# A change to a kernel

A Trainium2 kernel in Tile. Each change is traced through the code before it is run; then its result is given, and at the end why.

## The inputs

From the reference program:

~~~python
D_MODEL = 1024
BATCH = 1
SEQ = 256
DEPTH = 1
CHUNK = 64
CONV_DIM = D_MODEL
CONV_WIDTH = 31
GLA_HEADS = 4
GLA_DK = D_MODEL // 2
GLA_DV = D_MODEL
GLA_HK = GLA_DK // GLA_HEADS
GLA_HV = GLA_DV // GLA_HEADS
GATE_RANK = 16
GATE_TAU = 16.0
N_GROUPS = 8
EXPERTS_PER_GROUP = 8
N_EXPERTS = N_GROUPS * EXPERTS_PER_GROUP
TOP_K = 2
D_EXPERT = D_MODEL // 2
MOE_BLOCK = 128
LN_EPS = 1e-5
RMS_EPS = 1e-6
DEEPNORM_ALPHA = (2.0 * DEPTH) ** 0.25
DEEPNORM_BETA = (8.0 * DEPTH) ** -0.25
IN_SPLITS = (CONV_DIM, CONV_DIM, GLA_DK, GLA_DK, GLA_DV, GLA_DV, GATE_RANK, D_MODEL, D_MODEL)
D_IN_PROJ = sum(IN_SPLITS)
PLE_DIM = 256
EPS = 1e-6
LRU_WIDTH = 1024
LRU_BLOCKS = 8
LRU_BLOCK = LRU_WIDTH // LRU_BLOCKS
LRU_CONV = 4
LRU_C = 8.0
N_HEADS = 8
HEAD_DIM = 128
N_KV_HEADS = 2
GROUP = N_HEADS // N_KV_HEADS
ATTN_WIDTH = N_HEADS * HEAD_DIM
KV_WIDTH = N_KV_HEADS * HEAD_DIM
IDX_HEADS = 8
IDX_DIM = 64
TOPK_MAX = 256
Q_BLOCK = 128
N_BUCKETS = 32
MAX_DISTANCE = 128
D_FF = 3072
def setup_inputs(seed=0):
    out = dict(first_inputs(seed))
    for name, value in second_inputs(seed + 1).items():
        if name != "x":
            out[name + "_2"] = value
    return out
def setup_inputs(seed=0):
    import zlib
    import numpy as np
    out = dict(_drawn_inputs(seed))
    spreads = {}
    factors = {'b_in': 3.885,
     'conv_b': 3.681,
     'conv_ln_g': 2.86,
     'conv_ln_b': 5.34,
     'b_conv_out': 4.132,
     'b_gate_up': 3.554,
     'gla_norm_g': 3.708,
     'b_router_group': 6.873,
     'b_router_expert': 7.423,
     'lru_conv_b_2': 4.165,
     'lru_ba_2': 64.0,
     'lru_bx_2': 43.147,
     'q_norm_2': 8.0,
     'k_norm_2': 8.0,
     'ffn_conv_b_2': 8.0,
     'ple_norm_2': 7.568}
    for name, (base, spread) in spreads.items():
        noise = np.random.default_rng([zlib.crc32(name.encode()), seed]).standard_normal(out[name].shape)
        drawn = base * np.exp(spread * noise) if base else spread * noise
        out[name] = __import__('jax').numpy.asarray(drawn.astype(out[name].dtype))
    for name, factor in factors.items():
        out[name] = (out[name] * factor).astype(out[name].dtype)
    return out
~~~

## The kernel

This version passes the check below. Parts that the changes do not touch are left out, as marked.

~~~python
import math
from contextlib import ExitStack
import numpy as np
import concourse.bass as bass
import concourse.tile as tile
from concourse import mybir
F32 = mybir.dt.float32
F32R = mybir.dt.float32r
I32 = mybir.dt.int32
U32 = mybir.dt.uint32
AF = mybir.ActivationFunctionType
ALU = mybir.AluOpType
AX = mybir.AxisListType
PSUM = bass.MemoryType.PSUM
T = 256
D = 1024
P = 128
KC = D // P
# ... lines 19 to 23 left out
N_EXP = 64
CAP = 32
# ... lines 26 to 84 left out
def layout(inp):
# ... lines 86 to 88 left out
    out["x"] = np.ascontiguousarray(x.reshape(NT, P, D).transpose(1, 0, 2)).reshape(P, NT * D)
    out["xT"] = np.ascontiguousarray(x.T.reshape(KC, P, T).transpose(1, 0, 2)).reshape(P, KC * T)
# ... lines 91 to 103 left out
    out["wsm"] = np.ascontiguousarray(wf.reshape(KC, P, -1).transpose(1, 0, 2)).reshape(P, -1)
# ... lines 105 to 109 left out
    wm = np.empty((N_EXP, 6, P, 2, 1024), np.float32)
    wm[:, 0:4, :, :, 0:512] = g["w1"][0].reshape(N_EXP, 4, 2, P, 512).transpose(0, 1, 3, 2, 4)
    wm[:, 0:4, :, :, 512:1024] = g["w3"][0].reshape(N_EXP, 4, 2, P, 512).transpose(0, 1, 3, 2, 4)
    wm[:, 4:6] = g["w2"][0].reshape(N_EXP, 4, P, 2, 512).transpose(0, 3, 2, 1, 4).reshape(N_EXP, 2, P, 2, 1024)
    out["wm"] = wm.reshape(N_EXP, 6, P, 2048)
# ... lines 115 to 125 left out
    out["wsm2"] = np.ascontiguousarray(w.reshape(KC, P, -1).transpose(1, 0, 2)).reshape(P, -1)
# ... lines 127 to 129 left out
    wp = g["w_ple_proj_2"][0].reshape(2, P, 2, 512).transpose(2, 1, 0, 3).reshape(2, P, D)
# ... lines 131 to 154 left out
class Builder:
    def __init__(self, tc, I, ctx, probe=None):
        self.tc, self.nc, self.I = tc, tc.nc, I
# ... lines 158 to 161 left out
        self.after, self.ready = None, []
        pool = lambda **k: ctx.enter_context(tc.tile_pool(**k))
        self.cpool = pool(name="cpool", bufs=1)
        self.ring = pool(name="ring", bufs=N_RING[0])
# ... lines 166 to 171 left out
        self.x1 = self.cpool.tile([P, NT, D], F32, tag="x1", name="x1")
        self.pa, self.pb = pool(name="pa", bufs=1), pool(name="pb", bufs=1)
        self.gain = self.cpool.tile([P, D], F32, tag="gain", name="gain")
# ... lines 175 to 177 left out
    def t(self, pool, shape, tag, dt=F32, bufs=None):
        kw = {} if bufs is None else {"bufs": bufs}
        return pool.tile(shape, dt, tag=tag, name=self.nm(tag), **kw)
# ... lines 181 to 295 left out
    def setup(self):
        nc, I = self.nc, self.I
# ... lines 298 to 300 left out
        self.xt = self.t(self.ring, [P, KC, T], "w")
        for h in range(2):
            hs = slice(4 * h, 4 * h + 4)
            nc.sync.dma_start(self.xt[:, hs, :], I["xT"].rearrange("p (k t) -> p k t", k=KC)[:, hs, :])
# ... lines 305 to 308 left out
        self.wsm = self.t(cp, [P, KC, 88], "wsm")
        self.rel = self.t(cp, [32, 8], "rel")
        nc.sync.dma_start(self.wsm, I["wsm"].rearrange("p (k c) -> p k c", k=KC))
# ... lines 312 to 317 left out
    def block1(self):
        nc, I, tc = self.nc, self.I, self.tc
        self.W, self.wi = I["w1"], 0
        ident = self.c("ident")
        with ExitStack() as es:
# ... lines 323 to 340 left out
            xh, xl = s8([P, KC, T], F32R), s8([P, KC, T], F32R)
# ... lines 342 to 357 left out
            def dec0():
                ps = self.ps()
                for k in range(KC):
                    nc.tensor.matmul(ps[:16, :T], self.wsm[:, k, 0:16], xtv[:, k, :], start=(k == 0), stop=(k == KC - 1))
# ... lines 362 to 388 left out
            acc = self.t(self.pa, [P, 8, T], "w")
# ... lines 390 to 398 left out
            pa = {}
            def ev_g(j, o):
                sg = e2([P, 2, T])
                for i in range(2):
                    m = 2 * j + i
                    nc.scalar.activation(sg[:, i, :], o[:, i, :], AF.Sigmoid, bias=self.v("b_g", m))
                    nc.vector.scalar_tensor_tensor(u[:, m, :], pa[j][:, i, :], self.v("b_a", m), sg[:, i, :], ALU.add, ALU.mult)
                self.bg += [lambda m=m, k=k: tap(m, k) for k in reversed(range(CW)) for m in (2 * j, 2 * j + 1)]
            for i in range(4):
                self.proj_T(1, xh, xl, pa.__setitem__, i)
# ... lines 409 to 519 left out
            self.early.append(self.load(I["wm"][0, 5], self.pa))
# ... lines 521 to 525 left out
            ln = self.t(s, [P, 2 * D], "w")
            for i, n in enumerate(("ln1_g", "ln1_b")):
                o, w = ROW[n]
                nc.sync.dma_start(ln[:, i * D:(i + 1) * D], I["row"][0:1, o:o + w].to_broadcast([P, w]))
# ... lines 530 to 537 left out
            def rbias0():
                ps = self.ps()
                for k in range(KC):
# ... lines 541 to 551 left out
            self.ln1 = st, ln[:, 0:D], ln[:, D:2 * D]
    def conv_norm(self, acc, s8, q4, g4, zs):
# ... lines 554 to 557 left out
        def n1():
# ... lines 559 to 561 left out
            nc.scalar.mul(mean, ps[:, :T], 1.0 / D)
# ... lines 563 to 572 left out
        def n3():
            for t in range(NT):
                rs = self.t(self.small, [P, 1], "crs")
                self.rpow(rs, pv[t][:, 0:1], 1.0 / D, LN_EPS)
# ... lines 577 to 591 left out
    def route(self, q, al, pool):
# ... lines 593 to 602 left out
        x1T = self.t(pool, [P, KC, T], "w")
# ... lines 604 to 608 left out
        for t in range(NT):
# ... lines 610 to 619 left out
            for k in range(KC):
                nc.tensor.matmul(ps[:, :72], x1T[:, k, ts], self.wsm[:, k, 16:88], start=(k == 0), stop=(k == KC - 1))
# ... lines 622 to 669 left out
        rk = self.rk
# ... lines 671 to 674 left out
        nc.vector.scalar_tensor_tensor(rk, ps[:, 0:128].rearrange("p (t e) -> p t e", t=NT), 1.0, ind, ALU.add, ALU.mult)
        nc.vector.tensor_scalar(rk, rk, -1.0, None, ALU.add)
# ... lines 677 to 688 left out
        for t in range(NT):
            spread(self.wt[:, t, :], e1, t)
# ... lines 691 to 695 left out
        self.probe("rk", rk)
        self.probe("wt", self.wt)
        return cnt
    def gather(self, G, xg, ne):
        nc = self.nc
        n = ne * CAP
        for k in range(KC):
# ... lines 703 to 706 left out
            eng(xg[:, k, :n], ps[:, :n])
    def expert(self, wts, xg, c0, ys, r0, q, last=False):
        nc = self.nc
        pa = self.ps()
        for k in range(KC):
            w = wts[k // 2][:, (k % 2) * 1024:(k % 2 + 1) * 1024]
            for j in range(4):
                nc.tensor.matmul(pa[j * 32:(j + 1) * 32, :256], xg[:, k, c0:c0 + CAP], w[:, j * 256:(j + 1) * 256],
                                 start=(k == 0), stop=(k == KC - 1), tile_position=(0, j * 32), skip_group_check=True)
        h = self.t(q, [64, 256], "h")
        nc.scalar.activation(h, pa[0:64, :256], AF.Silu)
        nc.vector.tensor_tensor(h, h, pa[64:128, :256], ALU.mult)
        pt = self.ps()
        for i in range(2):
            nc.tensor.transpose(pt[:, i * 64:(i + 1) * 64], h[:, i * P:(i + 1) * P], self.c("ident")[0:64, 0:64])
        hT = self.t(q, [P, 2, 2, CAP], "hT")
        nc.vector.tensor_copy(hT, pt[:, 0:128].rearrange("p (i a c) -> p i a c", i=2, a=2))
        for c in range(2):
            py = self.ps()
            for k in range(4):
                w = wts[4 + c][:, k * 512:(k + 1) * 512]
                for j in range(4):
                    nc.tensor.matmul(py[j * 32:(j + 1) * 32, :P], hT[:, k % 2, k // 2, :], w[:, j * P:(j + 1) * P],
                                     start=(k == 0), stop=(k == 3), tile_position=(0, j * 32), skip_group_check=True)
            if last:
                eng = nc.scalar.copy if c else nc.vector.tensor_copy
                eng(ys[:, c * P:(c + 1) * P], py[:, :P])
                continue
            for j in range(4):
                eng = nc.scalar.copy if j % 2 else nc.vector.tensor_copy
                eng(ys[r0:r0 + CAP, c * 512 + j * P:c * 512 + (j + 1) * P], py[j * 32:(j + 1) * 32, :P])
    def combine(self, WT, ys, rows=P):
        for t in range(NT):
            for c in range(2):
                self.nc.tensor.matmul(self.acc[t][c], WT[:rows, t * P:(t + 1) * P], ys[:rows, c * 512:(c + 1) * 512],
                                      start=False, stop=True, skip_group_check=True)
    def moe(self):
        nc, tc = self.nc, self.tc
        wm = self.I["wm"]
        with ExitStack() as es:
            es.enter_context(self.moe_ctx)
            pool = lambda **k: es.enter_context(tc.tile_pool(side="right", **k))
            q = pool(name="mq", bufs=2)
            s = pool(name="ms", bufs=1)
            self.rk = self.t(s, [P, NT, 64], "rk", bufs=1)
            self.wt = self.t(s, [P, NT, 64], "wt", bufs=1)
            r3 = es.enter_context(ExitStack())
            ring3 = r3.enter_context(tc.tile_pool(name="ring3", bufs=N_RING[2], side="right"))
            cnt = self.route(self.t(s, [P, D], "ys"), self.t(s, [P, NT, 4 * CAP], "W"), ring3)
            rk, wt = self.rk, self.wt
            iota = self.c("iota")
            turn = [self.s1, self.pb, self.s1, self.s1, self.g8, self.pa] + [self.ring2] * N_RING[1] + [self.g8] * 3 \
                + [self.s1] * 2 + [self.ring] * N_RING[0] + [ring3] * N_RING[2]
            self.nl = 6
            def load(src):
                if self.early:
                    return self.early.pop(0)
                pool = turn[self.nl % len(turn)]
                self.nl += 1
                return load(src) if pool is self.pb and self.rb is not None else self.load(src, pool)
            self.rb = None
            for g in range(16):
                gs = slice(g * 4, (g + 1) * 4)
                G = self.t(s, [P, NT, 4 * CAP], "G")
                W = self.t(s, [P, NT, 4 * CAP], "W")
                for t in range(NT):
                    Gv = G[:, t].rearrange("p (e c) -> p e c", c=CAP)
                    nc.vector.tensor_tensor(
                        Gv, iota[:, 0:CAP].rearrange("p (o c) -> p o c", o=1).to_broadcast([P, 4, CAP]),
                        rk[:, t, gs].rearrange("p (e o) -> p e o", o=1).to_broadcast([P, 4, CAP]), ALU.is_equal)
                    nc.vector.tensor_tensor(
                        W[:, t].rearrange("p (e c) -> p e c", c=CAP), Gv,
                        wt[:, t, gs].rearrange("p (e o) -> p e o", o=1).to_broadcast([P, 4, CAP]), ALU.mult)
                xg = self.t(s, [P, KC, 4 * CAP], "xg")
                self.gather(G, xg, 4)
                ps = self.ps()
                for t in range(NT):
                    nc.tensor.transpose(ps[:, t * P:(t + 1) * P], W[:, t, :], self.c("ident"))
                WT = self.t(s, [P, T], "WT")
                nc.scalar.copy(WT, ps[:, :T])
# ... lines 787 to 792 stand in the diff
                        lg, lb = lgb[:, 0:D], lgb[:, D:]
                        rows = self.spread_row(lg, "ln2_g") + self.spread_row(lb, "ln2_b")
                    if e == 62:
                        for f in rows:
                            f()
                    self.expert(wts, xg, i * CAP, ys, i * CAP, q)
                    if e == 1:
                        tabs = self.moe_rest_tables(cnt, s)
                    if e == E_BIAS:
                        self.rb = self.t(self.pb, [P, 8, T], "w")
# ... lines 803 to 810 stand in the diff
                for c in range(2):
                    self.ln_stats(st, t, c, self.acc[t][c])
            ss = self.t(self.small, [P, NT, 2], "rss")
            for t in range(NT):
                self.norm_end(self.x1[:, t, :], self.norm_gain(st, t, self.acc[t], self.x1[:, t, :], lg)[0], lb)
                for c in range(2):
                    self.sq_half(ss, t, c)
            self.probe("x2", self.x1)
            r3.close()
            return ss
    def moe_rest_tables(self, cnt, s):
        nc = self.nc
        f = lambda tag: self.t(s, [P, 64], tag, bufs=1)
        st, en = f("nbs"), f("nbe")
        w = self.t(s, [P, NT, 4 * CAP], "W")
        nb, tmp = w[:, 0, 0:64], w[:, 1, 0:64]
        nc.vector.tensor_scalar(nb, cnt, float(CAP), None, ALU.is_gt)
        for m in range(2, T // CAP):
            nc.vector.tensor_scalar(tmp, cnt, float(CAP * m), None, ALU.is_gt)
            nc.vector.tensor_tensor(nb, nb, tmp, ALU.add)
        nc.vector.tensor_tensor_scan(en, self.ones[:, 0:64], nb, 0.0, ALU.mult, ALU.add)
        nc.vector.tensor_tensor(st, en, nb, ALU.subtract)
        tot = self.t(s, [P, 1], "ntot", I32, bufs=1)
        nc.vector.tensor_copy(tot, en[:, 63:64])
        jc = self.t(s, [P, 1], "jc", bufs=1)
        nc.vector.memset(jc, 0.0)
        return st, en, tot, jc
    def moe_rest(self, tabs, rk, wt, s, q):
        nc, tc = self.nc, self.tc
        st, en, tot, jc = tabs
        iota = self.c("iota")
        total = nc.values_load(tot[0:1, 0:1], min_val=0, max_val=N_BLK)
        with tc.If(total > 0):
            with tc.For_i(0, total, 1):
                S = self.t(s, [P, 64], "rS", bufs=1)
                a = self.t(s, [P, 64], "ra", bufs=1)
                nc.vector.tensor_scalar(S, st, jc, None, ALU.is_le)
                nc.vector.tensor_scalar(a, en, jc, None, ALU.is_gt)
                nc.vector.tensor_tensor(S, S, a, ALU.mult)
                ef = self.t(s, [P, 2], "ref", bufs=1)
                ei = self.t(s, [P, 1], "rei", I32, bufs=1)
                nc.vector.tensor_tensor(a, S, iota, ALU.mult)
                nc.vector.tensor_reduce(ef[:, 0:1], a, AX.X, ALU.add)
                nc.vector.tensor_copy(ei, ef[:, 0:1])
                nc.vector.tensor_scalar(a, st, jc, -1.0, ALU.subtract, ALU.mult)
                nc.vector.scalar_tensor_tensor(a, a, 1.0, S, ALU.add, ALU.mult)
                nc.vector.tensor_reduce(ef[:, 1:2], a, AX.X, ALU.add)
                nc.vector.tensor_scalar(ef[:, 1:2], ef[:, 1:2], float(CAP), None, ALU.mult)
                G = self.t(s, [P, NT, CAP], "rG", bufs=1)
                Wr = self.t(s, [P, NT, CAP], "rW", bufs=1)
                rw = self.t(s, [P, NT, 2], "rrw", bufs=1)
                for t in range(NT):
                    for i, src in enumerate((rk, wt)):
                        nc.vector.tensor_tensor(a, S, src[:, t, :], ALU.mult)
                        nc.vector.tensor_reduce(rw[:, t, i:i + 1], a, AX.X, ALU.add)
                    nc.vector.tensor_tensor(rw[:, t, 0:1], rw[:, t, 0:1], ef[:, 1:2], ALU.subtract)
                    nc.vector.tensor_scalar(G[:, t, :], iota[:, 0:CAP], rw[:, t, 0:1], None, ALU.is_equal)
                    nc.vector.tensor_scalar(Wr[:, t, :], G[:, t, :], rw[:, t, 1:2], None, ALU.mult)
                nc.vector.tensor_scalar(jc, jc, 1.0, None, ALU.add)
                e = nc.sync.value_load(ei[0:1, 0:1], min_val=0, max_val=N_EXP - 1)
                wts = [self.load(self.I["wm"][bass.ds(e, 1), j].rearrange("o p c -> (o p) c"), self.s1 if j < 2 else self.g8)
                       for j in range(6)]
                xg = self.t(s, [P, KC, 4 * CAP], "xg")
                self.gather(G, xg, 1)
                ps = self.ps()
                for t in range(NT):
                    nc.tensor.transpose(ps[0:CAP, t * P:(t + 1) * P], Wr[:, t, :], self.c("ident"))
                tail = self.t(self.pa, [P, 2048], "w")
                ys, WT = tail[:, 0:D], tail[:, D:D + T]
                nc.vector.tensor_copy(WT[0:CAP, :], ps[0:CAP, :T])
                self.expert(wts, xg, 0, ys, 0, q)
                self.combine(WT, ys, CAP)
    def early_bias(self, j0, n, rel):
        nc = self.nc
        o, _ = CON["buck"]
        ps = self.ps()
        for i in range(n):
            j = j0 + i
            x = 127 - j if j < 128 else 127 + 128 - (j - 128)
            nc.tensor.matmul(ps[:, i * 8:(i + 1) * 8], self.con[0:32, o + x:o + x + P], rel, start=True, stop=True)
        nc.vector.tensor_copy(self.rb[:, :, j0:j0 + n], ps[:, :n * 8].rearrange("p (j h) -> p h j", h=8))
    def sq_half(self, ss, t, c):
        j = self.ps()
        self.nc.scalar.activation(j, self.x1[:, t, c * 512:(c + 1) * 512], AF.Square, scale=D ** -0.5, accum_out=ss[:, t, c:c + 1])
    def rms_T(self, ss, s8, q):
        nc = self.nc
        hi, lo = s8([P, KC, T], F32R), s8([P, KC, T], F32R)
        rs = self.t(self.small, [P, NT], "rrs")
        for t in range(NT):
            m = self.t(self.small, [P, 1], "rms")
            nc.vector.tensor_scalar(m, ss[:, t, 0:1], ss[:, t, 1:2], RMS_EPS, ALU.add, ALU.add)
            nc.gpsimd.tensor_tensor(rs[:, t:t + 1], m, self.mhalf[:, :1], ALU.pow)
        for t in range(NT):
            xs = self.t(q, [P, D], "q", bufs=self.nq)
            for b in range(2):
                bs = slice(b * 512, (b + 1) * 512)
                nc.vector.scalar_tensor_tensor(xs[:, bs], self.x1[:, t, bs], rs[:, t:t + 1], self.gain[:, bs], ALU.mult, ALU.mult)
                ps = self.ps()
                for i in range(4):
                    f = 4 * b + i
                    nc.tensor.transpose(ps[:, i * P:(i + 1) * P], xs[:, f * P:(f + 1) * P], self.c("ident"))
                r = self.split_psum(hi[:, 4 * b:4 * b + 4, t * P:(t + 1) * P], lo[:, 4 * b:4 * b + 4, t * P:(t + 1) * P],
                                ps.rearrange("p (i t) -> p i t", i=4))
        return hi, lo, r
    def softplus_neg(self, out, lam):
        nc = self.nc
        f = lambda tag: self.t(self.small, [P, 8], tag)
        a, e, y, y2, z = f("sp1"), f("sp2"), f("sp3"), f("sp4"), f("sp5")
        nc.scalar.activation(a, lam, AF.Abs)
        nc.scalar.activation(e, a, AF.Exp, scale=-1.0)
        nc.vector.tensor_scalar(y, e, 2.0, None, ALU.add)
        nc.vector.reciprocal(y, y)
        nc.vector.tensor_tensor(y, y, e, ALU.mult)
        nc.vector.tensor_tensor(y2, y, y, ALU.mult)
        nc.vector.memset(z, 1.0 / 19.0)
        for k in (17, 15, 13, 11, 9, 7, 5, 3, 1):
            nc.vector.tensor_tensor(z, z, y2, ALU.mult)
            nc.vector.tensor_scalar(z, z, 1.0 / k, None, ALU.add)
        nc.vector.scalar_tensor_tensor(z, z, 2.0, y, ALU.mult, ALU.mult)
        nc.vector.tensor_scalar(a, lam, -1.0, 0.0, ALU.mult, ALU.max)
        nc.vector.tensor_tensor(out, z, a, ALU.add)
    def ple(self, c):
        nc = self.nc
        w = self.t(self.ring, [P, 2048], "w")
        nc.sync.dma_start(w[:, 0:1536], self.I["wpp"][c])
        pss = []
        for t in range(NT):
            pss.append(self.ps())
            for k in range(2):
                nc.tensor.matmul(pss[t], w[:, D + k * T + t * P:D + k * T + (t + 1) * P], w[:, k * 512:(k + 1) * 512],
                                 start=(k == 0), stop=(k == 1))
        return pss
    def block2(self, out, ss):
        nc, I, tc = self.nc, self.I, self.tc
        self.W, self.wi = I["w2"], 0
        x = self.x1
        ident = self.c("ident")
        def q4(shape, dt=F32):
            return self.t(qp, shape, "q", dt)
        with ExitStack() as es:
            self.hl = es.enter_context(tc.tile_pool(name="hl2", bufs=3))
            s = es.enter_context(tc.tile_pool(name="s2", bufs=6))
            inner = es.enter_context(ExitStack())
            qp = inner.enter_context(tc.tile_pool(name="q2", bufs=7))
            self.nq = 7
            def s8(shape, dt=F32):
                return self.t(s, shape, "s", dt)
            c8 = self.t(self.small, [P, 8], "c8", bufs=1)
            self.softplus_neg(c8, self.v("lam", 0, 8))
            nc8 = self.t(self.small, [P, 8], "nc8", bufs=1)
            nc.vector.tensor_scalar(nc8, c8, -8.0, None, ALU.mult)
            nc.vector.tensor_scalar(c8, c8, 8.0, None, ALU.mult)
# ... lines 963 to 965 left out
            at = inner.enter_context(tc.tile_pool(name="at", bufs=1))
# ... lines 967 to 1041 left out
            qT = self.t(self.pa, [P, 8, T], "w")
# ... lines 1043 to 1061 left out
            wsm2 = self.t(self.ring, [P, KC, 72], "w")
            nc.sync.dma_start(wsm2, I["wsm2"].rearrange("p (k c) -> p k c", k=KC))
            wsh, wsl = self.split(wsm2, [P, KC, 72], self.hl)
            kiT = self.t(at, [P, T], "kiT")
            ps = self.ps()
            for k in range(KC):
                nc.tensor.matmul(ps[0:72, :T], wsh[:, k, :], xh[:, k, :], start=(k == 0), stop=False)
                nc.tensor.matmul(ps[0:72, :T], wsh[:, k, :], xl[:, k, :], start=False, stop=False)
                nc.tensor.matmul(ps[0:72, :T], wsl[:, k, :], xh[:, k, :], start=False, stop=(k == KC - 1))
# ... lines 1071 to 1214 left out
            pp = self.t(self.pa, [P, NT, D], "w")
# ... lines 1216 to 1270 left out
def kernel(**inputs):
# ... lines 1272 to 1275 left out
    arrays, I = {}, {}
    for name, a in lay.items():
        arrays[f"in_{name}_dram"] = a
        I[name] = nc.dram_tensor(f"in_{name}_dram", a.shape, mybir.dt.from_np(a.dtype), kind="ExternalInput").ap()
    out = nc.dram_tensor("out_0_dram", (1, T, D), F32, kind="ExternalOutput").ap()
# ... lines 1281 to 1288 left out
~~~

## The check

Each version is built for the chip and then run in the instruction-level simulator with its race detector on. The run must end, and the outputs must be finite and agree with the reference within bounds. A version can fail by a data race, a semaphore race, a deadlock, NaN or inf, wrong values, a read of memory that it has not written, or a refusal by the build. The simulator fills memory that was never written with NaN and refuses most reads of bytes that still belong to an earlier tile. Tile gives a tile its slot at its first write; tiles of one tag take their slots in the order in which the code first writes them, while other ready work may be reordered; a deadlock over slots is found when the kernel is built.

## Change 1, to the kernel above

~~~diff
--- before.py
+++ after.py
@@ -787,6 +787,8 @@
                 ys = self.t(s, [P, D], "ys")
                 for i in range(4):
                     e = 4 * g + i
+                    if e == N_EXP - 1:
+                        self.moe_rest(tabs, rk, wt, s, q)
                     wts = [load(wm[e, j]) for j in range(6)]
                     if e == 60:
                         lgb = self.t(ring3, [P, 2048], "w")
@@ -803,8 +805,6 @@
                     j = N_BIAS * (e - E_BIAS)
                     if 0 <= j < T:
                         self.early_bias(j, min(N_BIAS, T - j), self.rel)
-                if g == 15:
-                    self.moe_rest(tabs, rk, wt, s, q)
                 self.combine(WT, ys)
             st = self.t(self.small, [P, NT, 2, 6], "bst", bufs=1)
             for t in range(NT):
~~~

### Trace

1. The hunks.
- Hunk 1 adds `if e == N_EXP - 1: self.moe_rest(tabs, rk, wt, s, q)` ahead of `wts = [load(...)]` for expert 63. It touches the tags of `moe_rest`: pool `s` (`ms`, `bufs=1`) tags "rS", "ra", "ref", "rei", "rG", "rW", "rrw", "xg"; pool `q` tags "h", "hT"; weight slots in `self.s1`, `self.g8`; `self.pa` tag "w"; `self.ps()` banks; `self.acc`.
- Hunk 2 removes the same call from after the expert loop of `g == 15`, just before `self.combine(WT, ys)`.

2. Position. `N_EXP - 1` = 63 = 4·15 + 3, so the call comes at g = 15, i = 3. Groups 0 to 14 emit the same code as before. In group 15 the old order was experts 60, 61, 62, 63, `moe_rest`, `combine`. The new order is experts 60, 61, 62, `moe_rest`, loads for 63, expert 63, `combine`. `tabs` is set at `e == 1`, so the name exists at e = 63.

3. Tiles of pool `s` that live across the call. For g = 15 the outer code makes "G", "W", "xg", "WT", "ys".
- G and W: last read by `self.gather(G, xg, 4)` and the transposes of `W[:, t, :]`, both before the expert loop. `moe_rest` uses "rG" and "rW", separate tags.
- WT and ys: read by `self.combine(WT, ys)` after the call in both versions. `moe_rest` avoids those tags with `tail = self.t(self.pa, [P, 2048], "w")` and `ys, WT = tail[:, 0:D], tail[:, D:D + T]`. These two names do not clash.
- xg is left, taken in step 4.

4. The tag "xg". The outer tile is `xg = self.t(s, [P, KC, 4 * CAP], "xg")`, shape [128, 8, 128], in `s = pool(name="ms", bufs=1)`, with no `bufs` argument: one slot. It is written by `eng(xg[:, k, :n], ps[:, :n])` with n = 128. Its readers are the matmuls `xg[:, k, c0:c0 + CAP]` with c0 = i·32: columns 0:32 for expert 60, 32:64 for 61, 64:96 for 62, 96:128 for 63.
Inside the `For_i` body of `moe_rest` stands the same line, `xg = self.t(s, [P, KC, 4 * CAP], "xg")`, then `self.gather(G, xg, 1)`, which writes columns 0:32 of the new tile. Same pool, same tag, same single slot.

5. Does the outer tile still have readers when the inner one needs the slot? In the old order all four experts preceded the call, so the outer tile was released after the matmuls of expert 63 and the inner tile took the slot. In the new order `self.expert(wts, xg, i * CAP, ys, i * CAP, q)` for e = 63 follows the call and uses the Python name `xg` of `moe`, which still denotes the outer tile. Its 32 matmuls (8 k × 4 j) read columns 96:128. The release of the outer tile depends on them. The first write of the inner tile needs the slot and so waits for that release.

6. Can expert 63 run ahead of the block and free the slot? The inner write sits in `with tc.If(total > 0):` around `with tc.For_i(0, total, 1):`. A Tile `If` block is scheduled as one unit, with no outside instruction interleaved, and expert 63 is traced after it. Further ties between the two through shared slots depend on the lines that define `self.ps()`, `self.load` and `N_RING`, which are left out. With the block standing at its traced place, the chain is: inner "xg" write waits for the outer release; the release waits for the expert 63 matmuls; those come after the block ends; the block cannot end without the inner write. That is a cycle over the slot. It does not depend on the run-time value of `total`, since slots are assigned at build.

7. Disjoint columns (0:32 against 96:128) do not help: a slot is handed over per tile, not per column range.

8. Remaining places.
- Weight loads: `moe_rest` calls `self.load` directly and leaves `self.nl` untouched, so expert 63 gets the same pools from `turn`. Its loads are now traced after the block, when the weights of expert 62 have had their last read; no weight tile of expert 63 is held across the block.
- `self.pa` "w": `tail` follows whichever earlier weight tile held the slot, from expert 62 or before, with all readers traced earlier.
- `q` tags "h", "hT": `bufs=2`, each tile is consumed inside its own `expert` call.
- `lgb` from `ring3` (e = 60, filled at e = 62): `moe_rest` takes nothing from `ring3`.
- `self.acc`: `combine` uses `start=False`; the rest blocks accumulate before the combine of group 15, as before.

9. Weighing. One fault stands, the single-slot "xg" held by the outer tile across a block that must write a new tile of that tag. It is structural, independent of data and timing, and met at build, ahead of any read of stale bytes in simulation. The forecast is a deadlock over the "xg" slot, found when the kernel is built.

Verdict before the run: it deadlocks (chance of passing: 4 in 100).

### Result

The version deadlocked.

~~~text
DeadlockException: Deadlock detected!
Tile xg_1320_10059 (needed by I-9993, BassTileConditionalBlock from kernel.py::843) is waiting for a slot of tag 'xg' of pool 'ms' (bufs=1); all of that tag's slots are held by xg_1254_9640.
Tile w_1385_10423 (needed by I-10424, InstDMACopy from kernel.py::208) is waiting for a slot of tag 'w' of pool 'ring' (bufs=4); all of that tag's slots are held by w_1337_10184, w_1338_10186, w_1339_10188, w_1368_10369.
If the tiles on a line above must be live at the same time, raise bufs= for their tag or give some of them another tag.
  line 1281, in kernel: with tile.TileContext(nc) as tc, ExitStack() as ctx:
~~~

## Trying a fix

Steps 4 to 6 found this fault: `xg_1254_9640` is the outer tile awaiting expert 63, and `xg_1320_10059` the one `moe_rest` makes in 'ms' (bufs=1). The 'ring' line likely follows from it. Columns 0:32 are free after expert 60, so the outer tile can be lent.

~~~diff
--- before.py
+++ after.py
@@ -789,5 +789,5 @@
                     e = 4 * g + i
                     if e == N_EXP - 1:
-                        self.moe_rest(tabs, rk, wt, s, q)
+                        self.moe_rest(tabs, rk, wt, s, q, xg)
                     wts = [load(wm[e, j]) for j in range(6)]
                     if e == 60:
@@ -836,5 +836,5 @@
         nc.vector.memset(jc, 0.0)
         return st, en, tot, jc
-    def moe_rest(self, tabs, rk, wt, s, q):
+    def moe_rest(self, tabs, rk, wt, s, q, xg):
         nc, tc = self.nc, self.tc
         st, en, tot, jc = tabs
@@ -871,5 +871,4 @@
                 wts = [self.load(self.I["wm"][bass.ds(e, 1), j].rearrange("o p c -> (o p) c"), self.s1 if j < 2 else self.g8)
                        for j in range(6)]
-                xg = self.t(s, [P, KC, 4 * CAP], "xg")
                 self.gather(G, xg, 1)
                 ps = self.ps()
~~~

No second "xg" tile is asked for, so the cycle goes, with no added SBUF. The block rewrites columns 0:32, last needed by expert 60; expert 63 reads 96:128, untouched. Writing an outer tile inside the loop already happens with `jc`. The remaining risk is a second deadlock over weight slots in `ring`, `s1`, `g8` or `pa`, whose loader is left out; expert 63's loads follow the block, which makes that unlikely. Chance of passing: 86 in 100.

The patched version passed the check.

The run confirms that lending the outer tile removes the deadlock and that the program passes; it was not run on a chip. The patch cures the fault for the check: the block asks for no slot of "xg", and its columns 0:32 do not touch the 96:128 of expert 63. It gives up no part of the change. The remark that a second deadlock over weight slots was unlikely guessed at the left-out loader, and none appeared. Its ground, that expert 63's loads follow the block, is true of the traced order only. The message lists `w_1337_10184`, `w_1338_10186` and `w_1339_10188` as holders in `ring` while the block still waits. They are numbered after the block's `xg_1320_10059`, and the block takes nothing from `ring`, so these are loads of expert 63 that went ahead of it. The patched run has no 'ring' wait left, so that line followed from the "xg" fault.

## Why change 1 failed

The deciding rule comes from the pool's declaration and the build's message: a tag with `bufs=1` has one slot, which is freed only after the last reader of its holder, and a conditional block asks for what it needs as one unit. Before the change the same line in `moe_rest` was safe, because all four experts of group 15 were traced before the call and the outer tile had no reader left.

On a chip. The build stops while the instructions are being ordered, so no program exists and nothing reaches a chip.

The trace in hindsight. Steps 4 to 6 decided it, and they hold. Step 6 took the block to stand ahead of expert 63, with `self.ps()`, `self.load` and `N_RING` left out. The message bears this out for the matmuls, since the outer tile was still held while the conditional block waited; which tie kept them from running ahead is not in the printed lines. Step 8 was wrong that no weight tile of expert 63 is held across the block: the traced order does not keep its loads behind the block, and the message shows three of them holding slots of `ring` while the block waits. Step 8 also rested in part on the left-out `self.load`; the patched version keeps `tail` in `self.pa` and the same weight loads, so those places held no second fault in that run.

To carry over. When a call that allocates tiles inside `tc.If` or `tc.For_i` is moved earlier, list each tag it allocates and check whether an outer tile of the same tag, with no spare slot in `bufs`, still has a reader traced after the block.
